# A change to a kernel

A Trainium2 kernel in raw Bass. Each change is traced through the code before it is run; then its result is given, and at the end why.

## The inputs

From the reference program:

~~~python
D_MODEL = 1024
BATCH = 1
SEQ = 256
DEPTH = 2
HEAD_DIM = 64
N_HEADS = 4
BRANCH_WIDTH = N_HEADS * HEAD_DIM
N_BRANCHES = 4
Q_BLOCK = 128
RMS_EPS = 1e-6
DSW_PATTERNS = ((128, 1), (512, 4), (2048, 16))
MLA_Q_RANK = 192
MLA_KV_RANK = 128
MLA_NOPE_DIM = 64
MLA_ROPE_DIM = 32
MLA_V_DIM = 64
ROPE_THETA = 10000.0
NSA_CMP_BLOCK = 32
NSA_CMP_STRIDE = 16
NSA_CMP_HIDDEN = 128
NSA_SEL_BLOCK = 64
NSA_TOP_N = 16
NSA_WINDOW = 512
NSA_KV_DIM = 64
NSA_FORCE_SCORE = 1e9
N_ALIBI_HEADS = 8
D_IN = sum(w for _, w in IN_SPLITS)
N_MIXERS = 2
N_ATTN_LAYERS = (DEPTH + 1) // 2
N_RWKV_LAYERS = DEPTH // 2
DA_HEADS = 8
DA_HEAD_DIM = D_MODEL // (2 * DA_HEADS)
DA_QBLOCK = 128
RMS_EPS_2 = 1e-5
RW_HEAD = 64
RW_HEADS = D_MODEL // RW_HEAD
RW_DECAY_LORA = max(32, int(round(1.8 * D_MODEL ** 0.5 / 32)) * 32)
RW_AAA_LORA = max(32, int(round(1.8 * D_MODEL ** 0.5 / 32)) * 32)
RW_MV_LORA = max(32, int(round(1.3 * D_MODEL ** 0.5 / 32)) * 32)
RW_GN_EPS = 64e-5
MOE_GROUPS = 4
def setup_inputs(seed=0):
    out = dict(first_inputs(seed))
    for name, value in second_inputs(seed + 1).items():
        if name != "x":
            out[name + "_2"] = value
    return out
def setup_inputs(seed=0):
    import zlib
    import numpy as np
    out = dict(_drawn_inputs(seed))
    spreads = {}
    factors = {'mla_q_norm': 7.563,
     'mla_kv_norm': 4.418,
     'nsa_b1': 8.0,
     'nsa_b2': 6.786,
     'b_merge': 8.0,
     'attn_subln_g_2': 6.259,
     'rw_w1_2': 8.0,
     'rw_w2_2': 8.0,
     'rw_a0_2': 5.66,
     'rw_k_k_2': 8.0,
     'rw_k_a_2': 7.034,
     'rw_lnx_g_2': 22.492,
     'rw_lnx_b_2': 24.318,
     'moe_rg_b_2': 8.0,
     'moe_re_b_2': 8.0}
    for name, (base, spread) in spreads.items():
        noise = np.random.default_rng([zlib.crc32(name.encode()), seed]).standard_normal(out[name].shape)
        drawn = base * np.exp(spread * noise) if base else spread * noise
        out[name] = __import__('jax').numpy.asarray(drawn.astype(out[name].dtype))
    for name, factor in factors.items():
        out[name] = (out[name] * factor).astype(out[name].dtype)
    return out
~~~

## The kernel

This version passes the check below. Parts that the changes do not touch are left out, as marked.

~~~python
import math
from contextlib import ExitStack
import numpy as np
import concourse.bass as bass
from concourse import mybir
F = mybir.dt.float32
ALU = mybir.AluOpType
ACT = mybir.ActivationFunctionType
AX = mybir.AxisListType.X
ADD, SUB, MUL, MAX, MIN = ALU.add, ALU.subtract, ALU.mult, ALU.max, ALU.min
P = 128
S = 256
D = 1024
NT = 2
KT = 8
# ... lines 16 to 18 left out
CAP = 32
# ... lines 20 to 24 left out
def tables():
# ... lines 26 to 29 left out
    cnt = np.zeros((S, S))
# ... lines 31 to 36 left out
        for tt in range(NT):
# ... lines 38 to 40 left out
    per_tile("bc", np.stack([np.where(dist >= 0, -sl_c[h] * dist, NEG) for h in HORD]))
# ... lines 42 to 47 left out
    for tt in range(NT):
# ... lines 49 to 58 left out
    out["idn"] = np.eye(P)
    i = np.arange(P)
    out["upp"] = (i[:, None] > i[None, :]).astype(float)
    out["one"] = np.ones((P, P))
    out["hnd32"] = (i[:, None] // 64 == np.arange(32)[None, :]).astype(float)
    out["dnh"] = (i[:, None] % 32 == i[None, :] // 64).astype(float)
    out["hnd"] = (i[:, None] // 64 == np.arange(2)[None, :]).astype(float)
    a, b = i[:, None] % 64, np.arange(64)[None, :]
    out["mlt"] = (a < b).astype(float)
    out["mle"] = (a <= b).astype(float)
    out["m16"] = ((a < b) & (a // 16 == b // 16)).astype(float)
    out["n16"] = ((a > b) & (a // 16 == b // 16)).astype(float)
    out["m32"] = ((a < b) & (a // 16 != b // 16) & (a // 32 == b // 32)).astype(float)
    out["n32"] = ((a > b) & (a // 16 != b // 16) & (a // 32 == b // 32)).astype(float)
    out["m64"] = ((a < b) & (a // 32 != b // 32)).astype(float)
    out["n64"] = ((a > b) & (a // 32 != b // 32)).astype(float)
# ... lines 75 to 81 stand in the diff
FIRST_TABLES = ("ba0", "ba1", "bc0", "bc1", "cm0", "cm1", "st0", "cos", "sin", "upp")
class Done:
    def __init__(self, sem):
        self.sem, self.n, self.at, self.known = sem, 0, {}, False
    def one(self, name=None):
        self.n += 1
# ... lines 88 to 90 left out
    def to(self, count, name=None):
        by, self.n = count - self.n, count
        assert by > 0
        if name is not None:
            self.name(name)
        return self.sem, by
    def name(self, name):
        assert not self.known or self.at[name] == self.n, (name, self.at[name], self.n)
        self.at[name] = self.n
    def __call__(self, name):
        return self.sem, self.at[name] if self.known else 1
    def all(self):
# ... lines 103 to 115 left out
class Slots:
# ... lines 117 to 130 left out
    def last(self, name):
        self.of[name] = len(self.tiles) - 1
        return self.tiles[-1]
    def __call__(self, name):
        return self.tiles[self.of.get(name, 0)]
class Chunks:
    def __init__(self, sems):
        self.sems, self.at = sems, {}
    def landed(self, name):
        k, _, count = self.at.get(name, (0, None, 16))
        return self.sems[k], count
# ... lines 142 to 145 left out
def bc(ap, shape):
    return ap.to_broadcast(shape)
# ... lines 148 to 159 left out
def memory(nc, T, out, ctx):
    m = Memory()
    tabs = tables()
    def sb(name, w, parts=P):
        return ctx.enter_context(nc.sbuf_tensor(name, [parts, w], F))[:, :]
# ... lines 165 to 167 left out
    m.dve, m.act, m.pool, m.pe = Done(sem("dve_done")), Done(sem("act_done")), Done(sem("pool_done")), Done(sem("pe_done"))
    m.engines = (m.dve, m.act, m.pool, m.pe)
    m.ps = Slots([ctx.enter_context(nc.psum_tensor(f"ps{i}", [P, 1024], F))[:, :] for i in range(4)])
    m.ring = [sb(f"ring{i}", SLOT) for i in range(RING)]
    m.w = Chunks([sem(f"ring_landed{i}") for i in range(RING + MORE)])
    m.x_landed, m.consts_landed, m.first_landed = sem("x_landed"), sem("consts_landed"), sem("first_landed")
    m.rows_landed, m.stored = sem("rows_landed"), sem("stored")
    m.n_rows = 0
    m.x = sb("x", 2 * D).rearrange("p (t d) -> p t d", t=NT)
    m.hb = sb("hb", 2 * D).rearrange("p (t d) -> p t d", t=NT)
# ... lines 178 to 189 stand in the diff
    m.tcom = sb("tcom", sum(tabs[k].shape[1] for k in common))
    o = 0
    for k in common:
        tab[k] = m.tcom[:, o:o + tabs[k].shape[1]]
        o += tabs[k].shape[1]
    for t in range(NT):
        tab[f"cz{t}"] = sb(f"cz{t}", tabs[f"cz{t}"].shape[1])
    m.idn = tab["idn"]
    m.vec = sb("vec", T["vecs"].shape[1])
    m.row = sb("row", T["rows"].shape[1])
    m.rw36 = sb("rw36", 2 * KT * 36).rearrange("p (l k n) -> p l k n", l=2, k=KT)
    m.lnr = sb("lnr", 2 * D).rearrange("p (a d) -> p a d", a=2)
# ... lines 202 to 216 left out
        tab[k] = carve(tabs[k].shape[1])
# ... lines 218 to 235 left out
    at[0] = z0
    f.cq = carve(704).rearrange("p (t n) -> p t n", t=NT)
    f.cT = carve(768).rearrange("p (k s) -> p k s", k=3)
    at[0] = z0
    f.blk, f.kcv = carve(960).rearrange("p (q a n) -> p q a n", q=32, a=2), carve(256)
    at[0] = b0
# ... lines 242 to 244 left out
    at[0] = b0
# ... lines 246 to 248 left out
    at[0] = b0 + 512
    f.ob = carve(512).rearrange("p (t n) -> p t n", t=NT)
    f.sp, f.lg = [m.Sb[1], m.Sb[0]], [m.Pb[1], m.Pb[0]]
    at[0] = 0
# ... lines 253 to 259 left out
    at[0] = 0
    e = m.moe = Memory()
    e.acc = m.mT.rearrange("p k s -> p (k s)").rearrange("p (t d) -> p t d", t=NT)
    e.gates, e.sel, e.pos = (carve(64).rearrange("p (t n) -> p t n", t=NT) for _ in range(3))
    e.flag, e.flag2 = (carve(16).bitcast(mybir.dt.int32) for _ in range(2))
    e.pad = carve(1)
    e.xe = [carve(1024) for _ in range(2)]
    e.ogT = [carve(512) for _ in range(2)]
    e.oh = carve(256)
    scratch = at[0]
# ... lines 270 to 280 stand in the diff
    e.lo = carve(72).rearrange("p (t n) -> p t n", t=NT)
    e.ex, e.eq, e.k1, e.k2 = (carve(64).rearrange("p (t n) -> p t n", t=NT) for _ in range(4))
    e.mx, e.gp, e.ix, e.m1, e.m2 = (carve(2) for _ in range(5))
    e.g_oh = carve(8).rearrange("p (t n) -> p t n", t=NT)
    e.em, e.e2 = (carve(64).rearrange("p (t n) -> p t n", t=NT) for _ in range(2))
    at[0] = 0
# ... lines 287 to 289 left out
    r.rT, r.kT, r.kk, r.aT, r.Lc = (big() for _ in range(5))
# ... lines 291 to 294 left out
    mark = at[0]
    r.xx, r.xa, r.lw = (big() for _ in range(3))
    r.xb, r.xc = m.mT, m.hb.rearrange("p t d -> p (t d)").rearrange("p (k s) -> p k s", k=KT)
    r.loT, r.om = carve(256), carve(8)
    r.bT, r.aa = r.aT, r.kk
    at[0] = mark
    r.own = [carve(1024) for _ in range(6)]
    r.mu, r.va = ([carve(16) for _ in range(2)] for _ in range(2))
    r.S = [None, r.st.rearrange("p k n -> p (k n)"), tab["cz1"][:, 0:512], tab["cz1"][:, 512:1024]]
    return m
def tensor_program(t, m):
    pe, act, dve, pool = m.pe, m.act, m.dve, m.pool
    tab, idn, hT, x = m.tab, m.idn, m.hT, m.x
    ps = m.ps
    ps.restart()
    def mm(lst, name=None):
        for n, (o, l, r, first, last) in enumerate(lst):
            i = t.matmul(o, l, r, start=first, stop=last, skip_group_check=True)
            if n == len(lst) - 1:
                i.then_inc(*pe.one(name))
    def mm_to(lst, count, name):
        for n, (o, l, r, first, last) in enumerate(lst):
            i = t.matmul(o, l, r, start=first, stop=last, skip_group_check=True)
            if n == len(lst) - 1:
                i.then_inc(*pe.to(count, name))
    def tr(lst, name=None):
        for n, (o, a, e) in enumerate(lst):
            i = t.transpose(o, a, e)
            if n == len(lst) - 1:
                i.then_inc(*pe.one(name))
    def tile(name, *free):
        p, old = ps.take(name, *free)
        for engine, done in old:
            t.wait_ge(*engine(done))
        return p
# ... lines 330 to 336 left out
    def attn(T, score, vals, *ready):
# ... lines 338 to 350 left out
        def values():
            for i in (1, 0):
                p = tile(f"{T} pv{i}", (dve, f"{T} o{i}"))
                t.wait_ge(*act(f"{T} pt{i}"))
# ... lines 355 to 362 left out
    def first_layer(l):
        f, L = m.first, f"l{l} "
        qT, kT, v, gates = f.qT, f.kT, f.v, []
# ... lines 366 to 368 left out
        def tok_major(name, wn, w, kw, c0, *free):
            p = tile(L + name, *free)
            o = p.rearrange("p (t n) -> p t n", t=NT)
            t.wait_ge(*m.w.landed(L + wn))
            mm(proj_tok(hT, wcols(m.w(L + wn), KT, kw), KT, [o[:, i, 0:w] for i in range(NT)], slice(c0, c0 + w)), L + name)
        def heads_T(name, wn, kw, c0, n, *free):
            p = tile(L + name, *free)
            t.wait_ge(*m.w.landed(L + wn))
            mm(proj_T(wcols(m.w(L + wn), KT, kw), hT, KT,
                      [(p[:, i * 256:(i + 1) * 256], slice(c0 + i * P, c0 + (i + 1) * P)) for i in range(2 * n)]), L + name)
        def fill(n=2):
            for _ in range(n):
# ... lines 381 to 385 left out
                t.wait_ge(*m.w.landed(wn))
# ... lines 387 to 399 left out
        def merge(b):
            wn = L + f"branch{b}"
            w = wcols(m.w(wn), 2, D)
            for half in range(2):
                name = L + f"merge{b}{half}"
                p = tile(name, (dve, name + " out"))
                t.wait_ge(*m.w.landed(wn))
# ... lines 407 to 414 left out
        lst = proj_tok(hT, wcols(m.w(L + "in1"), KT, 512), KT, [o[:, i, :] for i in range(NT)], slice(0, 512))
        t.wait_ge(*m.w.landed(L + "in1"))
# ... lines 417 to 443 left out
        lst = []
# ... lines 445 to 455 left out
        lst = []
# ... lines 457 to 480 left out
        t.wait_ge(*m.w.landed(L + "in4"))
        lst = [(p[:, 0:256], wv[:, k, 0:128], hT[:, k, :], k == 0, k == 7) for k in range(KT)]
# ... lines 483 to 490 left out
        lst = []
# ... lines 492 to 504 left out
        t.wait_ge(*m.w.landed(L + "nsa1"))
# ... lines 506 to 518 left out
        lst = [(p[64 * hh:64 * hh + 64, 0:32], m.w2n[l][:, 0, :], f.hid[:, 0, :], True, True) for hh in range(2)]
# ... lines 520 to 536 left out
        for i in (1, 0):
            p = tile(L + f"n pv{i}", (dve, L + f"n o{i}"))
            t.wait_ge(*act(L + f"n pt{i}"))
# ... lines 540 to 557 left out
        sp, lst = f.sp, []
# ... lines 559 to 569 left out
        lst = []
# ... lines 571 to 583 left out
        for i in range(NT):
            p = tile(L + f"out{i}", (dve, L + f"x{i}"))
            ws = [wcols(m.w(L + f"wout{half}"), KT, 512) for half in range(2)]
            for half in range(2):
                t.wait_ge(*m.w.landed(L + f"wout{half}"))
# ... lines 589 to 597 left out
    def product(n, srcT, i, part, ks):
        name = f"{n} out{i}"
        if ks[0] == 0:
            tile(name, (dve, f"{n} ln{i}"))
            ps.held.add(ps.of[name])
            for half in range(2):
                t.wait_ge(*m.w.landed(f"{n} wo{half}"))
# ... lines 605 to 621 left out
    def diff_attention():
        d = m.diff
        units = [(g, i) for g in range(4) for i in (1, 0)]
        def opened(n, part, *free):
            if part == 0:
                tile(n, *free)
                ps.held.add(ps.of[n])
                t.wait_ge(*m.w.landed(n))
# ... lines 630 to 651 left out
        def back(g, i):
            n = f"da{g}{i} "
            a = (d.Sb, d.S2)[g % 2][i][:, 0:2 * P * (i + 1)]
            p = tile(n + "tr", (act, n + "pt"))
# ... lines 656 to 658 left out
            t.wait_ge(*act(n + "pt"))
# ... lines 660 to 710 left out
    def moe(l):
        e, M = m.moe, f"moe{l} "
# ... lines 713 to 721 left out
        psum = ps.tiles
        pg, pt = psum[2], psum[3]
# ... lines 724 to 735 left out
        for half in range(2):
            gather(psum[0][:, 512 * half:512 * half + 512], half, M + f"first gather{half}")
        t.wait_ge(*dve(M + "0 places"))
        gates_T(psum[1][:, 0:512], M + "first gatesT")
        for pr in range(E // 2):
            N, N0, N1 = M + f"{pr} ", M + f"{pr - 1} ", M + f"{pr + 1} "
            wg, wd = [N + f"gu{q}" for q in range(4)], [N + f"dn{q}" for q in range(2)]
            gv, dv = ([wcols(m.w(w), 2, 2 * D) for w in ws] for ws in (wg, wd))
            before = m.pe.n
# ... lines 745 to 747 left out
            with t.If(many != 0):
                most = t.value_load(e.flag2[0:1, pr:pr + 1], min_val=0, max_val=1)
                with t.If(most != 0):
                    t.wait_ge(*dve(N + "all in"))
                    t.wait_ge(*act(N + "all in"))
                    for w in wg:
                        t.wait_ge(*m.w.landed(w))
                    for a in range(2):
                        bufs = (psum[0], psum[1]) if a else (pg, pt)
                        lst = [(dst[:, n * 256:(n + 1) * 256], gv[k // 2][:, k % 2, a * D + c * 512 + n * P:a * D + c * 512 + (n + 1) * P],
# ... lines 758 to 764 stand in the diff
                    next_four(pr, pg, N + "f ")
                    for w in wd:
                        t.wait_ge(*m.w.landed(w))
                    t.wait_ge(*dve(N + "f hid1"))
                    for a in range(2):
                        h3 = e.hid[a].rearrange("p (k s) -> p k s", k=4)
                        if a:
                            t.wait_ge(*act(N1 + "all in"))
                            t.wait_ge(*dve(N + "f xe"))
                        for i in range(NT):
                            buf = (pg, pt)[i] if a else psum[i]
                            lst = [(buf[:, n * 512:(n + 1) * 512], h3[:, k, i * P:(i + 1) * P],
# ... lines 777 to 823 stand in the diff
                if pr:
                    t.wait_ge(*act(N0 + "s gu"))
                else:
                    t.wait_ge(*act(N + "all in"))
                if pr == 0:
                    t.wait_ge(*dve(M + "first xe"))
                elif pr % 2 == 0:
                    t.wait_ge(*dve(N0 + "s xe"))
                for q in range(4):
# ... lines 833 to 839 stand in the diff
                next_four(pr, pt, N + "s ")
                t.wait_ge(*dve(N + "s hs"))
                for q in range(2):
# ... lines 843 to 856 stand in the diff
        ps.free = [((dve, M + "experts"), (act, M + "experts"))] * 4
        pe.name(M + "end")
        t.wait_ge(*dve(M + "end"))
        t.wait_ge(*act(M + "end"))
    def rwkv():
        r = m.rw
        B = blocks(m)
        for half, n in enumerate(("rw in0", "rw in1")):
            p = tile(n, (dve if half else act, n + " out"))
            tr([(p[:, (k % 4) * 256 + i * P:(k % 4) * 256 + i * P + P], x[:, i, k * P:(k + 1) * P], idn)
                for k in range(4 * half, 4 * half + 4) for i in range(NT)], n)
        def proj(name, ready, src):
            for half in range(2):
                n = f"rw {name}{half}"
                p = tile(n, (act, n))
                t.wait_ge(*m.w.landed(n))
# ... lines 873 to 879 left out
        t.wait_ge(*m.w.landed("rw lora1"))
# ... lines 881 to 884 left out
        for base, n_ in ((0, "lw"), (64, "aT")):
            for half in range(2):
# ... lines 887 to 889 left out
                t.wait_ge(*m.w.landed("rw lora2"))
# ... lines 891 to 900 left out
        lst = [(p[:, 0:256], lv[:, k, 128:256], r.xb[:, k, :], k == 0, k == 7) for k in range(KT)]
# ... lines 902 to 909 left out
        sg = r.xx[:, 2:4, :]
# ... lines 911 to 919 left out
        def values(half):
# ... lines 921 to 923 left out
            t.wait_ge(*m.w.landed(n))
# ... lines 925 to 945 left out
        def tokens(i, n, src):
# ... lines 947 to 950 left out
        t.wait_ge(*dve("rw kk out"))
# ... lines 952 to 955 left out
        for i in range(NT):
            t.wait_ge(*dve(f"rw{i} D out"))
# ... lines 958 to 1088 left out
def vector_program(v, m):
    pe, act, dve, pool = m.pe, m.act, m.dve, m.pool
    tab, x, ps, sml, vcol, rrow = m.tab, m.x, m.ps, m.sml, m.vcol, m.rrow
    def after_own():
        if dve.n:
            v.wait_ge(*dve.all())
    def tt(o, a, b, op, name=None):
        after_own()
        v.tensor_tensor(o, a, b, op).then_inc(*dve.one(name))
    def ts(o, a, s1, s2, op0, op1, name=None):
        after_own()
        if op1 is None:
            v.tensor_scalar(o, a, s1, None, op0).then_inc(*dve.one(name))
        else:
            v.tensor_scalar(o, a, s1, s2, op0, op1).then_inc(*dve.one(name))
    def stt(o, a, s, b, op0, op1, name=None):
        after_own()
        v.scalar_tensor_tensor(out=o, in0=a, scalar=s, in1=b, op0=op0, op1=op1).then_inc(*dve.one(name))
    def red(o, a, op, name=None):
        after_own()
        v.tensor_reduce(o, a, AX, op).then_inc(*dve.one(name))
    def rec(o, a, name=None):
        after_own()
        v.reciprocal(o, a).then_inc(*dve.one(name))
    def cp(o, a, name=None):
        after_own()
        v.tensor_copy(o, a).then_inc(*dve.one(name))
    def ms(o, val, name=None):
        after_own()
        v.memset(o, val).then_inc(*dve.one(name))
# ... lines 1119 to 1166 left out
    def first_layer(l):
# ... lines 1168 to 1172 left out
        def merge(b):
            for half in range(2):
                n = L + f"merge{b}{half}"
                sg = f.sgates[b][:, 1024 * half:1024 * half + 1024]
# ... lines 1177 to 1223 left out
        x1, x2 = qk[:, :, 0:16], qk[:, :, 16:32]
# ... lines 1225 to 1382 left out
    def diff_attention():
# ... lines 1384 to 1395 left out
        def front(g, i):
            n = f"da{g}{i}"
            if g > 1:
                v.wait_ge(*pe(f"da{g - 2}{i} tr"))
# ... lines 1400 to 1448 left out
    def route(l, i):
        e, M = m.moe, f"moe{l} "
        lo, eq, em, e2 = e.lo[:, i], e.eq[:, i], e.em[:, i], e.e2[:, i]
# ... lines 1452 to 1472 left out
        e, M = m.moe, f"moe{l} "
        tt(e.ex[:, :, 0:4], e.lo[:, :, 0:4], bc(e.mx.unsqueeze(2), [P, 2, 4]), SUB)
        tt(e.m2, e.m2, e.m1, SUB, M + "gates in")
    def gates_of(l):
        e, M = m.moe, f"moe{l} "
# ... lines 1478 to 1480 left out
        v.wait_ge(*act(M + "gates exp"))
# ... lines 1482 to 1490 left out
    def moe(l):
        e, M = m.moe, f"moe{l} "
        acc, pos, gates, psum = e.acc, e.pos, e.gates, ps.tiles
        ts(pos, e.sel, -1000.0, 1000.0, MUL, ADD)
        gate_in(l)
        pg, pt = psum[2], psum[3]
        oh4 = e.oh.rearrange("p (t e n) -> p t e n", t=NT, e=4)
        io = tab["ios"][:, 0:CAP]
        def places(four, name=None):
            if four < E // 4:
# ... lines 1501 to 1505 left out
                for q in range(2):
                    og5 = e.og[q].rearrange("p (t h e n) -> p t h e n", t=NT, h=2, e=2)
                    e2 = slice(4 * four + 2 * q, 4 * four + 2 * q + 2)
                    for h in range(2):
                        tt(og5[:, :, h], oh4[:, :, 2 * q:2 * q + 2, :], bc(gates[:, :, e2].unsqueeze(3), [P, 2, 2, CAP]), MUL,
                           name if q and h else None)
        def next_four(pr, buf, way):
            if pr // 2 + 1 < E // 4:
                v.wait_ge(*pe(way + "gather"))
                cp(e.xe[(pr // 2 + 1) % 2][:, 512 * (pr % 2):512 * (pr % 2) + 512], buf[:, 0:512])
                if pr % 2:
                    v.wait_ge(*pe(way + "gatesT"))
                    places(pr // 2 + 2)
            dve.name(way + "xe")
        p = ps(M + "count")
# ... lines 1521 to 1527 stand in the diff
            gates_of(l)
        v.wait_ge(*pe(M + "count"))
        tt(pos, pos, p[:, 0:64].rearrange("p (t n) -> p t n", t=NT), ADD)
        places(0, M + "0 places")
        v.wait_ge(*pool(M + "acc zero"))
        v.wait_ge(*pe(M + "first gather1"))
        cp(e.xe[0][:, 512:1024], psum[0][:, 512:1024], M + "first xe")
        v.wait_ge(*pe(M + "first gatesT"))
        places(1)
        dve.name(M + "0 all in")
        for pr in range(E // 2):
            N, N1 = M + f"{pr} ", M + f"{pr + 1} "
            before = dve.n
# ... lines 1541 to 1543 left out
            with v.If(many != 0):
                most = v.value_load(e.flag2[0:1, pr:pr + 1], min_val=0, max_val=1)
                with v.If(most != 0):
                    for a in range(2):
                        bufs = (psum[0], psum[1]) if a else (pg, pt)
                        v.wait_ge(*act(N + f"f sig{a}"))
                        tt(e.hid[a], e.hid[a], bufs[0], MUL)
                        tt(e.hid[a], e.hid[a], bufs[1], MUL, N + f"f hid{a}")
                    next_four(pr, pg, N + "f ")
                    for a in range(2):
                        for i in range(NT):
                            buf = (pg, pt)[i] if a else psum[i]
                            g = gates[:, i, 2 * pr + a:2 * pr + a + 1]
                            if a and i:
# ... lines 1558 to 1587 stand in the diff
                v.wait_ge(*act(N + "s sig"))
                tt(e.sg, e.sg, g5[:, :, :, 0], MUL)
                tt(e.hs, e.sg, g5[:, :, :, 1], MUL, N + "s hs")
                next_four(pr, pt, N + "s ")
                v.wait_ge(*pe(N + "s back0"))
# ... lines 1593 to 1599 stand in the diff
        v.wait_ge(*pe(M + "end"))
        v.wait_ge(*act(M + "end"))
    def rwkv():
        r = m.rw
        hT, xx, kT, kk, aT, Lc, lw, rT = m.hT, r.xx, r.kT, r.kk, r.aT, r.Lc, r.lw, r.rT
        B = blocks(m)
# ... lines 1606 to 1608 left out
        ts(xx[:, :, 0:1], hT[:, :, 0:1], -1.0, None, MUL, None)
        tt(xx[:, :, 1:S], hT[:, :, 0:S - 1], hT[:, :, 1:S], SUB)
        def mix(i, dst):
            for k in range(KT):
                stt(dst[:, k, :], xx[:, k, :], vcol("mu", 8 * i + k), hT[:, k, :], MUL, ADD, f"rw mix{i}" if k == KT - 1 else None)
# ... lines 1614 to 1620 left out
        v.wait_ge(*act("rw kk"))
# ... lines 1622 to 1631 left out
        for k in range(KT):
            after_own()
            v.tensor_tensor_scan(Lc[:, k, :], tab["rst"], lw[:, k, :], 0.0, MUL, ADD).then_inc(*dve.one())
# ... lines 1635 to 1641 left out
        for n0 in range(0, 4, 2):
            v.wait_ge(*pe(f"rw kk{n0}"))
# ... lines 1644 to 1655 left out
        v.wait_ge(*act("rw e2"))
# ... lines 1657 to 1756 left out
def scalar_program(s, m):
    pe, act, dve = m.pe, m.act, m.dve
    T, tab, x, ps, sml, vcol = m.T, m.tab, m.x, m.ps, m.sml, m.vcol
    def after_own():
        if act.n:
            s.wait_ge(*act.all())
    def fn(o, a, f, name=None, bias=None, scale=1.0, acc=None):
        after_own()
        k = {"scale": scale}
        if bias is not None:
            k["bias"] = bias
        if acc is not None:
            k["accum_out"] = acc
        s.activation(o, a, f, **k).then_inc(*act.one(name))
    def cp(o, a, name=None):
        after_own()
        s.activation(o, a, ACT.Copy).then_inc(*act.one(name))
# ... lines 1774 to 1795 left out
    def first_layer(l):
        f, L, gates = m.first, f"l{l} ", []
# ... lines 1798 to 1817 left out
        def powers(T, was):
            for i in (1, 0):
                if was:
                    s.wait_ge(*pe(f"{was} tr{i}"))
                exps(str(i), T, m.Sb[i], m.Pb[i], P * (i + 1))
        def turned(T):
            for i in (1, 0):
                s.wait_ge(*pe(f"{T} tr{i}"))
# ... lines 1826 to 1873 left out
        for i in (1, 0):
            s.wait_ge(*pe(L + f"s tr{i}"))
            exps(str(i), L + "n", m.Sb[i], m.Pb[i], 32)
        heads_out("d q", ((f.qT, "d qT"),))
        for i in (1, 0):
            s.wait_ge(*pe(L + f"n tr{i}"))
# ... lines 1880 to 1924 left out
    def diff_attention():
# ... lines 1926 to 1943 left out
        def back(g, i):
            n = f"da{g}{i} "
            s.wait_ge(*pe(n + "tr"))
            cp(d.PTb[i][:, 0:2 * P * (i + 1)], ps(n + "tr")[:, 0:2 * P * (i + 1)], n + "pt")
# ... lines 1948 to 1990 left out
    def moe(l):
        e, M = m.moe, f"moe{l} "
        psum = ps.tiles
        g4 = e.ex[:, :, 0:4]
        s.wait_ge(*dve(M + "gates in"))
        fn(g4, g4, ACT.Exp)
        fn(e.m2, e.m2, ACT.Exp, M + "gates exp")
        pg, pt = psum[2], psum[3]
# ... lines 1999 to 2002 left out
        def last(o, a, count, name):
            after_own()
            s.activation(o, a, ACT.Copy).then_inc(*act.to(count, name))
        s.wait_ge(*pe(M + "first gather0"))
        cp(e.xe[0][:, 0:512], psum[0][:, 0:512])
        s.wait_ge(*pe(M + "first gatesT"))
        cp(e.ogT[0], psum[1][:, 0:512])
        act.name(M + "0 all in")
        for pr in range(E // 2):
            N, N1 = M + f"{pr} ", M + f"{pr + 1} "
            before = act.n
# ... lines 2014 to 2016 left out
            with s.If(many != 0):
                most = s.value_load(e.flag2[0:1, pr:pr + 1], min_val=0, max_val=1)
                with s.If(most != 0):
                    for a in range(2):
                        bufs = (psum[0], psum[1]) if a else (pg, pt)
                        s.wait_ge(*pe(N + ("gu3" if a else "f gu0")))
# ... lines 2023 to 2045 stand in the diff
                s.wait_ge(*pe(N + "gu3"))
                cp(e.gu, pg[:, 0:512], N + "s gu")
                s.wait_ge(*pe(N + "s guT"))
# ... lines 2049 to 2055 stand in the diff
        s.wait_ge(*pe(M + "end"))
        s.wait_ge(*dve(M + "end"))
    def rwkv():
        r = m.rw
        B = blocks(m)
        s.wait_ge(*pe("rw in0"))
        cp(m.hT[:, 0:4, :], ps("rw in0").rearrange("p (k s) -> p k s", k=4), "rw in0 out")
        def proj_out(name, dst):
            for half in range(2):
                n = f"rw {name}{half}"
                s.wait_ge(*pe(n))
                cp(dst[:, 4 * half:4 * half + 4, :], ps(n).rearrange("p (k s) -> p k s", k=4), n)
# ... lines 2068 to 2075 left out
        for n_, dst, bias in (("lw", r.lw, "w0"), ("aT", r.aT, "a0")):
# ... lines 2077 to 2083 left out
        ln, sg = r.xx[:, 0:2, :], r.xx[:, 2:4, :]
# ... lines 2085 to 2100 left out
        for half in range(2):
# ... lines 2102 to 2104 left out
        def out(i, n, dst, mark=" out"):
# ... lines 2106 to 2161 left out
def gpsimd_program(g, m):
# ... lines 2163 to 2167 left out
    for l in range(L1):
# ... lines 2169 to 2171 left out
        g.memset(m.first.blk.rearrange("p q a n -> p (q a n)"), 0.0).then_inc(*pool.one(L + "blk zero"))
# ... lines 2173 to 2176 left out
    for l in range(2):
        M = f"moe{l} "
# ... lines 2179 to 2182 left out
        g.memset(m.moe.acc, 0.0).then_inc(*pool.one(M + "acc zero"))
        g.wait_ge(*dve(M + "experts"))
        rows(2 if l == 0 else 5)
        if l == 0:
            g.wait_ge(*dve(M + "end"))
            rows(4)
            for i in range(NT):
                d = blocks(m)[i]
                for src, dst in (("n", "Y"), ("d", "X")):
                    g.wait_ge(*dve(f"rw{i} {src}"))
                    if pool.n:
                        g.wait_ge(*pool.all())
                    g.tensor_tensor(u3(d[dst]), u3(d[src]), bc(m.tab["i64"].unsqueeze(1), [P, 16, 64]), ADD).then_inc(
# ... lines 2196 to 2198 left out
def sync_program(y, m):
# ... lines 2200 to 2211 left out
        m.w.at[name] = (k, ring[k], 16 * count[k])
# ... lines 2213 to 2217 left out
    def pieces(name, freed, *parts):
        k = slot(name, freed)
        for dst, src in parts:
            count[k] += 1
            y.dma_start(dst(ring[k]), src).then_inc(m.w.sems[k], 16)
        landing(k, name)
    def first_tables():
        n = 0
        for dst, src in ((m.row, T["rows"]), (m.tfirst, T["tfirst"]), (m.tab["cz0"], T["cz0"]), (m.tab["cz1"], T["cz1"])):
            y.dma_start(dst, src).then_inc(m.first_landed, 16)
# ... lines 2228 to 2231 left out
        for l in range(L1):
            for dst, src in ((m.w_uq[l][:, 0], T["mla_w_uq"][l, 0:P]), (m.w_uq[l][0:64, 1], T["mla_w_uq"][l, P:192]),
                             (m.w_ukv[l], T["mla_w_ukv"][l]), (m.w2n[l], T["nsa_w2"][l].rearrange("a p n -> p a n")),
                             (m.posT[l], T["pos"][l])):
                y.dma_start(dst, src).then_inc(m.first_landed, 16)
# ... lines 2237 to 2273 left out
        for half in range(2):
# ... lines 2275 to 2278 left out
    for half in range(2):
        cols(f"da wo{half}", T["attn_w_o_2"][0], 512 * half, 512, "da out0")
    def experts(l, was):
        M = f"moe{l} "
# ... lines 2283 to 2285 left out
        for pr in range(E // 2):
# ... lines 2287 to 2294 left out
    for half in range(2):
# ... lines 2296 to 2299 left out
    for half in range(2):
        cols(f"rw r{half}", wr[0], 512 * half, 512, f"rw r{half}")
    for half in range(2):
# ... lines 2303 to 2307 left out
    for half in range(2):
# ... lines 2309 to 2362 left out
    return np.concatenate(out, axis=2).reshape(*lead, P, -1)
# ... lines 2364 to 2417 left out
~~~

## The check

Each version is built for the chip and then run in the instruction-level simulator with its race detector on. The run must end, and the outputs must be finite and agree with the reference within bounds. A version can fail by a data race, a semaphore race, a deadlock, NaN or inf, wrong values, a read of memory that it has not written, or a refusal by the build. The simulator fills memory that was never written with NaN and refuses most reads of bytes that still belong to an earlier tile.

## Change 1, to the kernel above

~~~diff
--- before.py
+++ after.py
@@ -75,7 +75,7 @@
     out["mgt"] = (a > b).astype(float)
     out["i64"] = (a == b).astype(float)
     out["rog"] = np.tile(1000.0 - np.arange(4.0), (P, 1))
-    out["ios"] = np.tile(np.arange(64.0), (P, 1))
+    out["ios"] = np.tile(np.arange(96.0), (P, 1))
     out["roe"] = np.tile(1000.0 - np.arange(32.0), (P, 1))
     out["rst"] = np.tile((np.arange(S) % 64 != 0).astype(float), (P, 1))
     return {k: np.ascontiguousarray(v, np.float32) for k, v in out.items()}
@@ -178,12 +178,12 @@
     m.hT = sb("hT", 2 * D).rearrange("p (k s) -> p k s", k=KT)
     m.mT = sb("mT", 2 * D).rearrange("p (k s) -> p k s", k=KT)
     m.small, m.small_at, m.small_next = sb("small", 256), {}, 0
-    arena = m.arena = sb("arena", 21900)
+    arena = m.arena = sb("arena", 21868)
     at = [0]
     def carve(w):
         a = arena[:, at[0]:at[0] + w]
         at[0] += w
-        assert at[0] <= 21900, at[0]
+        assert at[0] <= 21868, at[0]
         return a
     tab = m.tab = {}
     common = [k for k in tabs if k not in FIRST_TABLES and k[0:2] != "cz"]
@@ -270,11 +270,13 @@
     e.gu, e.yb = carve(512), carve(512)
     e.hs, e.sg = (carve(256).rearrange("p (k a n) -> p k a n", k=4, a=2) for _ in range(2))
     e.hid = [m.hb[:, a, :] for a in range(2)]
-    e.x2 = m.hb[:, 0, 0:512].rearrange("p (k e n) -> p k e n", k=KT, e=2)
-    e.gu2, e.yb2 = m.hb[:, 0, 512:1024], m.hb[:, 1, 0:512]
-    e.hs2, e.sg2 = (m.hb[:, 1, 512 + 256 * i:768 + 256 * i].rearrange("p (k a n) -> p k a n", k=4, a=2) for i in range(2))
+    e.x2 = m.hb[:, 0, :]
+    e.gu2, e.yb2 = [tab["cz0"], tab["cz1"][:, 0:512]], [m.hb[:, 1, 0:512], tab["cz1"][:, 512:1024]]
+    own = [m.hb[:, 1, 512 + 256 * i:768 + 256 * i] for i in range(2)] + [carve(256), tab["cz1"][:, 0:256]]
+    e.hs2, e.sg2 = ([b.rearrange("p (k a n) -> p k a n", k=4, a=2) for b in own[i::2]] for i in range(2))
     long_ = m.lnr.rearrange("p a d -> p (a d)")
-    e.oh2, e.og2, e.ogT2 = long_[:, 0:128], long_[:, 512:768], long_[:, 1024:1280]
+    e.oh2 = long_[:, 0:256]
+    e.og2, e.ogT2 = ([long_[:, o + 256 * i:o + 256 + 256 * i] for i in range(2)] for o in (512, 1024))
     e.og = [long_[:, 1536 + 256 * i:1792 + 256 * i] for i in range(2)]
     e.lent = [carve(SLOT) for _ in range(MORE)]
     at[0] = scratch
@@ -758,7 +760,7 @@
                                 hT[:, k, :], k == 0, k == KT - 1)
                                for c, dst in enumerate(bufs) for n in range(4) for k in range(KT)]
                         if a:
-                            mm_to(lst, before + 11, N + "gu3")
+                            mm_to(lst, before + 14, N + "gu3")
                         else:
                             mm(lst, N + "f gu0")
                     t.wait_ge(*dve(N + "f hid0"))
@@ -777,47 +779,89 @@
                                     dv[k // 2][:, k % 2, a * D + n * 512:a * D + (n + 1) * 512], k == 0, k == 3)
                                    for n in range(2) for k in range(4)]
                             if a and i:
-                                mm_to(lst, before + 30, N + "out")
+                                mm_to(lst, before + 44, N + "out")
                             else:
                                 mm(lst, N + f"f down{a}{i}")
                     t.wait_ge(*dve(N1 + "all in"))
                 with t.Else():
                     pe.n = before
                     four, q2 = pr // 2 % 2, pr % 2
+                    x2 = e.x2.rearrange("p (k r e n) -> p k r e n", k=KT, r=2, e=2)
+                    xs = [e.xe[four].rearrange("p (k e n) -> p k e n", k=KT, e=4)[:, :, 2 * q2:2 * q2 + 2], x2[:, :, 0], x2[:, :, 1]]
+                    hs, yb = (e.hs, *e.hs2), (e.yb, *e.yb2)
+                    ogT = (e.ogT[four][:, 256 * q2:256 * q2 + 256], *e.ogT2)
+                    pgu = (pg[:, 0:512], pg[:, 512:1024], psum[0][:, 0:512])
+                    pdn = (pg[:, 0:512], pg[:, 512:1024], psum[0][:, 0:512])
+                    def gu_round(r, q):
+                        return [(pgu[r][64 * a + 32 * c:64 * a + 32 * c + 32, :], xs[r][:, 2 * q + kk, a, :],
+                                 gv[q][:, kk, a * D + c * 512:a * D + (c + 1) * 512], q + kk == 0, q == 3 and kk == 1)
+                                for kk in range(2) for a in range(2) for c in range(2)]
+                    def dn_round(r, q):
+                        return [(pdn[r][64 * n + 32 * a:64 * n + 32 * a + 32, :], hs[r][:, 2 * q + kk, a, :],
+                                 dv[q][:, kk, a * D + n * 512:a * D + (n + 1) * 512], q + kk == 0, q + kk == 2)
+                                for kk in range(2) for n in range(2) for a in range(2)]
+                    if pr:
+                        t.wait_ge(*act(N0 + "s gu"))
+                    else:
+                        t.wait_ge(*act(N + "all in"))
+                    if pr == 0:
+                        t.wait_ge(*dve(M + "first xe"))
+                    elif pr % 2 == 0:
+                        t.wait_ge(*dve(N0 + "s xe"))
+                    for q in range(2):
+                        t.wait_ge(*m.w.landed(wg[q]))
+                        mm(gu_round(0, q))
                     t.wait_ge(*dve(N + "m places"))
                     t.wait_ge(*act(N + "all in"))
-                    xs = [e.xe[four].rearrange("p (k e n) -> p k e n", k=KT, e=4)[:, :, 2 * q2:2 * q2 + 2], e.x2]
-                    hs, yb = (e.hs, e.hs2), (e.yb, e.yb2)
-                    ogT = (e.ogT[four][:, 256 * q2:256 * q2 + 256], e.ogT2)
-                    lst = [(psum[1][:, k * 64:(k + 1) * 64], x[:, i, k * P:(k + 1) * P], e.oh2[:, i * 64:(i + 1) * 64], i == 0, i == 1)
-                           for k in range(KT) for i in range(NT)]
-                    lst += [(psum[1][:, 512 + i * P:512 + (i + 1) * P], e.og2[:, i * P:(i + 1) * P], idn, True, True) for i in range(NT)]
-                    mm(lst, N + "m tokens")
-                    t.wait_ge(*act(N + "m x"))
+                    for half in range(2):
+                        mm([(psum[1][:, k * P:(k + 1) * P], x[:, i, k * P:(k + 1) * P], e.oh2[:, i * P:(i + 1) * P], i == 0, i == 1)
+                            for k in range(4 * half, 4 * half + 4) for i in range(NT)], N + f"m tokens{half}")
+                    tr([(pt[:, (2 * r + i) * P:(2 * r + i + 1) * P], e.og2[r][:, i * P:(i + 1) * P], idn)
+                        for r in range(2) for i in range(NT)], N + "m placesT")
                     for q in range(4):
                         t.wait_ge(*m.w.landed(wg[q]))
-                        mm_to([(pg[64 * a + 32 * c:64 * a + 32 * c + 32, 512 * r:512 * r + 512], xs[r][:, 2 * q + kk, a, :],
-                                gv[q][:, kk, a * D + c * 512:a * D + (c + 1) * 512], q + kk == 0, q == 3 and kk == 1)
-                               for kk in range(2) for r in range(2) for a in range(2) for c in range(2)], before + 8 + q, N + f"gu{q}")
-                    t.wait_ge(*act(N + "m gu"))
-                    tr([(psum[0][:, (4 * r + k) * P:(4 * r + k + 1) * P], g[:, k * P:(k + 1) * P], idn)
-                        for r, g in enumerate((e.gu, e.gu2)) for k in range(4)], N + "m guT")
+                        if q == 0:
+                            t.wait_ge(*act(N + "m x"))
+                        if q == 2:
+                            t.wait_ge(*dve(N + "m x"))
+                        if q < 3:
+                            mm_to([o for r in range(1 if q < 2 else 0, 3) for o in gu_round(r, q)], before + 8 + q, N + f"gu{q}")
+                    for r in range(3):
+                        if r < 2:
+                            mm(gu_round(r, 3), N + f"m gu{r}")
+                        else:
+                            mm_to(gu_round(r, 3), before + 14, N + "gu3")
+                    dst = (psum[0][:, 512:1024], psum[1][:, 0:512], psum[1][:, 512:1024])
+                    for r, g in enumerate((e.gu, *e.gu2)):
+                        t.wait_ge(*(dve if r == 1 else act)(N + f"m gu{r} out"))
+                        tr([(dst[r][:, k * P:(k + 1) * P], g[:, k * P:(k + 1) * P], idn) for k in range(4)], N + f"m guT{r}")
                     next_four(pr, pt, N + "m ")
-                    t.wait_ge(*dve(N + "m hs"))
                     for q in range(2):
                         t.wait_ge(*m.w.landed(wd[q]))
-                        mm_to([(psum[1][64 * n + 32 * a:64 * n + 32 * a + 32, 512 * r:512 * r + 512], hs[r][:, 2 * q + kk, a, :],
-                                dv[q][:, kk, a * D + n * 512:a * D + (n + 1) * 512], q + kk == 0, q + kk == 2)
-                               for kk in range(2) for r in range(2) for n in range(2) for a in range(2)], before + 20 + q, N + f"dn{q}")
-                    t.wait_ge(*act(N1 + "all in"))
-                    for i, buf in enumerate((psum[0], pg)):
-                        lst = [(buf[:, n * 512:(n + 1) * 512], ogT[r][64 * n:64 * n + 64, i * P:(i + 1) * P], yb[r][64 * n:64 * n + 64, :],
-                                r == 0, r == 1) for r in range(2) for n in range(2)]
-                        if i:
-                            mm_to(lst, before + 30, N + "out")
-                        else:
-                            mm(lst, N + "m back0")
-                    t.wait_ge(*dve(N1 + "all in"))
+                        for r in range(3):
+                            if q == 0:
+                                t.wait_ge(*dve(N + f"m hs{r}"))
+                            if q == 0 and r == 2:
+                                mm_to(dn_round(r, q), before + 26, N + "dn0")
+                            elif q == 0:
+                                mm(dn_round(r, q))
+                            elif r < 2:
+                                mm(dn_round(r, q), N + f"m dn{r}")
+                            else:
+                                mm_to(dn_round(r, q), before + 32, N + "dn1")
+                    for i, buf in enumerate((psum[1], psum[0])):
+                        for r in range(3):
+                            if i == 0:
+                                t.wait_ge(*(dve if r == 1 else act)(N + f"m yb{r}" if r < 2 else N1 + "all in"))
+                            lst = [(buf[:, n * 512:(n + 1) * 512], ogT[r][64 * n:64 * n + 64, i * P:(i + 1) * P], yb[r][64 * n:64 * n + 64, :],
+                                    r == 0, r == 2) for n in range(2)]
+                            if r < 2:
+                                mm(lst)
+                            elif i:
+                                mm_to(lst, before + 44, N + "out")
+                            else:
+                                mm(lst, N + "m back0")
+                    t.wait_ge(*dve(N + "m xe"))
             with t.Else():
                 pe.n = before
                 xp = e.xe[pr // 2 % 2].rearrange("p (k e n) -> p k e n", k=KT, e=4)
@@ -833,7 +877,7 @@
                     t.wait_ge(*m.w.landed(wg[q]))
                     mm_to([(pg[64 * a + 32 * c:64 * a + 32 * c + 32, 0:512], xp[:, 2 * q + kk, 2 * (pr % 2) + a, :],
                             gv[q][:, kk, a * D + c * 512:a * D + (c + 1) * 512], q + kk == 0, q == 3 and kk == 1)
-                           for kk in range(2) for a in range(2) for c in range(2)], before + 8 + q, N + f"gu{q}")
+                           for kk in range(2) for a in range(2) for c in range(2)], before + (8, 9, 10, 14)[q], N + f"gu{q}")
                 t.wait_ge(*dve(N + "all in"))
                 t.wait_ge(*act(N + "s gu"))
                 tr([(psum[0][:, k * P:(k + 1) * P], e.gu[:, k * P:(k + 1) * P], idn) for k in range(4)], N + "s guT")
@@ -843,14 +887,14 @@
                     t.wait_ge(*m.w.landed(wd[q]))
                     mm_to([(psum[0][64 * n + 32 * a:64 * n + 32 * a + 32, 512:1024], e.hs[:, 2 * q + kk, a, :],
                             dv[q][:, kk, a * D + n * 512:a * D + (n + 1) * 512], q + kk == 0, q + kk == 2)
-                           for kk in range(2) for n in range(2) for a in range(2)], before + 20 + q, N + f"dn{q}")
+                           for kk in range(2) for n in range(2) for a in range(2)], before + 26 + 6 * q, N + f"dn{q}")
                 t.wait_ge(*act(N1 + "all in"))
                 ogT = e.ogT[pr // 2 % 2][:, 256 * (pr % 2):256 * (pr % 2) + 256]
                 for i, buf in enumerate((psum[1], psum[0])):
                     lst = [(buf[:, n * 512:(n + 1) * 512], ogT[64 * n:64 * n + 64, i * P:(i + 1) * P], e.yb[64 * n:64 * n + 64, :],
                             True, True) for n in range(2)]
                     if i:
-                        mm_to(lst, before + 30, N + "out")
+                        mm_to(lst, before + 44, N + "out")
                     else:
                         mm(lst, N + "s back0")
         ps.restart()
@@ -1521,7 +1565,7 @@
         def behind_oh():
             cnt, cnt2 = sml(M + "cnt", 16), sml(M + "cnt2", 16)
             red(cnt, p[:, 64:96].rearrange("p (q a) -> p q a", a=2), MAX, M + "count")
-            ts(cnt2, cnt, 2 * CAP + 0.5, None, ALU.is_gt, None)
+            ts(cnt2, cnt, 3 * CAP + 0.5, None, ALU.is_gt, None)
             cp(e.flag2, cnt2)
             ts(cnt, cnt, CAP + 0.5, None, ALU.is_gt, None)
             cp(e.flag, cnt, M + "flags")
@@ -1558,30 +1602,39 @@
                                 v.wait_ge(*pe(N + "out"))
                                 after_own()
                                 v.scalar_tensor_tensor(out=acc[:, i, :], in0=buf, scalar=g, in1=acc[:, i, :],
-                                                       op0=MUL, op1=ADD).then_inc(*dve.to(before + 20, N1 + "all in"))
+                                                       op0=MUL, op1=ADD).then_inc(*dve.to(before + 26, N1 + "all in"))
                             else:
                                 v.wait_ge(*pe(N + f"f down{a}{i}"))
                                 stt(acc[:, i, :], buf, g, acc[:, i, :], MUL, ADD)
                 with v.Else():
                     dve.n = before
                     e2 = slice(2 * pr, 2 * pr + 2)
-                    oh24 = e.oh2.rearrange("p (t e n) -> p t e n", t=NT, e=2)
-                    og25 = e.og2.rearrange("p (t h e n) -> p t h e n", t=NT, h=2, e=2)
-                    io2 = tab["ios"][:, CAP:2 * CAP]
-                    tt(oh24, bc(pos[:, :, e2].unsqueeze(3), [P, 2, 2, CAP]), bc(io2.unsqueeze(1).unsqueeze(1), [P, 2, 2, CAP]), ALU.is_equal)
-                    for h in range(2):
-                        tt(og25[:, :, h], oh24, bc(gates[:, :, e2].unsqueeze(3), [P, 2, 2, CAP]), MUL, N + "m places" if h else None)
-                    v.wait_ge(*act(N + "m sig"))
-                    for r, (sg, hs) in enumerate(((e.sg, e.hs), (e.sg2, e.hs2))):
-                        g5 = psum[0][:, 512 * r:512 * r + 512].rearrange("p (k a c n) -> p k a c n", k=4, a=2, c=2)
+                    oh25 = e.oh2.rearrange("p (t r e n) -> p t r e n", t=NT, r=2, e=2)
+                    for r in range(2):
+                        io2 = tab["ios"][:, CAP * (r + 1):CAP * (r + 2)]
+                        tt(oh25[:, :, r], bc(pos[:, :, e2].unsqueeze(3), [P, 2, 2, CAP]), bc(io2.unsqueeze(1).unsqueeze(1), [P, 2, 2, CAP]), ALU.is_equal)
+                    for r in range(2):
+                        og25 = e.og2[r].rearrange("p (t h e n) -> p t h e n", t=NT, h=2, e=2)
+                        for h in range(2):
+                            tt(og25[:, :, h], oh25[:, :, r], bc(gates[:, :, e2].unsqueeze(3), [P, 2, 2, CAP]), MUL, N + "m places" if r and h else None)
+                    v.wait_ge(*pe(N + "m tokens1"))
+                    cp(e.x2[:, 512:1024], psum[1][:, 512:1024], N + "m x")
+                    v.wait_ge(*pe(N + "m gu1"))
+                    cp(e.gu2[0], pg[:, 512:1024], N + "m gu1 out")
+                    src = (psum[0][:, 512:1024], psum[1][:, 0:512], psum[1][:, 512:1024])
+                    for r, (sg, hs) in enumerate(((e.sg, e.hs), *zip(e.sg2, e.hs2))):
+                        g5 = src[r].rearrange("p (k a c n) -> p k a c n", k=4, a=2, c=2)
+                        v.wait_ge(*act(N + f"m sig{r}"))
                         tt(sg, sg, g5[:, :, :, 0], MUL)
-                        tt(hs, sg, g5[:, :, :, 1], MUL, N + "m hs" if r else None)
+                        tt(hs, sg, g5[:, :, :, 1], MUL, N + f"m hs{r}")
                     next_four(pr, pt, N + "m ")
+                    v.wait_ge(*pe(N + "m dn1"))
+                    cp(e.yb2[0], pg[:, 512:1024], N + "m yb1")
                     v.wait_ge(*pe(N + "m back0"))
-                    tt(acc[:, 0, :], acc[:, 0, :], psum[0], ADD)
+                    tt(acc[:, 0, :], acc[:, 0, :], psum[1], ADD)
                     v.wait_ge(*pe(N + "out"))
                     after_own()
-                    v.tensor_tensor(acc[:, 1, :], acc[:, 1, :], pg, ADD).then_inc(*dve.to(before + 20, N1 + "all in"))
+                    v.tensor_tensor(acc[:, 1, :], acc[:, 1, :], psum[0], ADD).then_inc(*dve.to(before + 26, N1 + "all in"))
             with v.Else():
                 dve.n = before
                 g5 = psum[0][:, 0:512].rearrange("p (k a c n) -> p k a c n", k=4, a=2, c=2)
@@ -1593,7 +1646,7 @@
                 tt(acc[:, 0, :], acc[:, 0, :], psum[1], ADD)
                 v.wait_ge(*pe(N + "out"))
                 after_own()
-                v.tensor_tensor(acc[:, 1, :], acc[:, 1, :], psum[0], ADD).then_inc(*dve.to(before + 20, N1 + "all in"))
+                v.tensor_tensor(acc[:, 1, :], acc[:, 1, :], psum[0], ADD).then_inc(*dve.to(before + 26, N1 + "all in"))
         dve.name(M + "experts")
         layer_norm(M, lambda i: acc[:, i, :], 2 if l == 0 else 5, (0, 1), lambda i: M + f"ln{i}")
         dve.name(M + "end")
@@ -2023,23 +2076,28 @@
                         s.wait_ge(*dve(N + "f hid0" if a else N + "all in"))
                         fn(e.hid[a], bufs[0], ACT.Sigmoid, N + f"f sig{a}")
                     next_four(pr, pg, N + "f ")
-                    last(e.pad[0:1], tab["one"][0:1, 0:1], before + 12, N1 + "all in")
+                    last(e.pad[0:1], tab["one"][0:1, 0:1], before + 15, N1 + "all in")
                 with s.Else():
                     act.n = before
-                    s.wait_ge(*pe(N + "m tokens"))
-                    cp(e.x2, psum[1][:, 0:512].rearrange("p (k e n) -> p k e n", k=KT, e=2))
-                    cp(e.ogT2, psum[1][:, 512:768], N + "m x")
+                    s.wait_ge(*pe(N + "m tokens0"))
+                    cp(e.x2[:, 0:512], psum[1][:, 0:512], N + "m x")
+                    s.wait_ge(*pe(N + "m placesT"))
+                    cp(e.ogT2[0], pt[:, 0:256])
+                    cp(e.ogT2[1], pt[:, 256:512])
+                    s.wait_ge(*pe(N + "m gu0"))
+                    cp(e.gu, pg[:, 0:512], N + "m gu0 out")
                     s.wait_ge(*pe(N + "gu3"))
-                    cp(e.gu, pg[:, 0:512])
-                    cp(e.gu2, pg[:, 512:1024], N + "m gu")
-                    s.wait_ge(*pe(N + "m guT"))
-                    for r, sg in enumerate((e.sg, e.sg2)):
-                        g5 = psum[0][:, 512 * r:512 * r + 512].rearrange("p (k a c n) -> p k a c n", k=4, a=2, c=2)
-                        fn(sg, g5[:, :, :, 0], ACT.Sigmoid, N + "m sig" if r else None)
+                    cp(e.gu2[1], psum[0][:, 0:512], N + "m gu2 out")
+                    src = (psum[0][:, 512:1024], psum[1][:, 0:512], psum[1][:, 512:1024])
+                    for r, sg in enumerate((e.sg, *e.sg2)):
+                        g5 = src[r].rearrange("p (k a c n) -> p k a c n", k=4, a=2, c=2)
+                        s.wait_ge(*pe(N + f"m guT{r}"))
+                        fn(sg, g5[:, :, :, 0], ACT.Sigmoid, N + f"m sig{r}")
                     next_four(pr, pt, N + "m ")
+                    s.wait_ge(*pe(N + "m dn0"))
+                    cp(e.yb, pg[:, 0:512], N + "m yb0")
                     s.wait_ge(*pe(N + "dn1"))
-                    cp(e.yb, psum[1][:, 0:512])
-                    last(e.yb2, psum[1][:, 512:1024], before + 12, N1 + "all in")
+                    last(e.yb2[1], psum[0][:, 0:512], before + 15, N1 + "all in")
             with s.Else():
                 act.n = before
                 g5 = psum[0][:, 0:512].rearrange("p (k a c n) -> p k a c n", k=4, a=2, c=2)
@@ -2049,7 +2107,7 @@
                 fn(e.sg, g5[:, :, :, 0], ACT.Sigmoid, N + "s sig")
                 next_four(pr, pt, N + "s ")
                 s.wait_ge(*pe(N + "dn1"))
-                last(e.yb, psum[0][:, 512:1024], before + 12, N1 + "all in")
+                last(e.yb, psum[0][:, 512:1024], before + 15, N1 + "all in")
         act.name(M + "experts")
         layer_norm(M, (0, 1))
         act.name(M + "end")
~~~

### Trace

1. Hunks in order.
   - `ios` grows to 96 columns and the arena shrinks by 32 columns.
   - `e.x2`, `e.gu2`, `e.yb2`, `e.hs2`, `e.sg2`, `e.oh2`, `e.og2` and `e.ogT2` take new places in `hb`, `cz0`, `cz1`, `lnr` and one `carve(256)`.
   - PE counts move: `gu3` to +14, `dn0`/`dn1` to +26/+32, `out` to +44.
   - The PE middle branch now runs three rounds of 32 tokens over all four PSUM tiles.
   - The short and full branches get the same milestone counts.
   - The upper flag threshold becomes `3 * CAP + 0.5`.
   - The DVE middle branch is rewritten and its final count is +26.
   - The ACT middle branch is rewritten and its final count is +15.

2. Space. The table adds 32 columns and the arena gives back 32, so the total of these allocations is unchanged. The MoE carve before `scratch` is 192+32+1+2048+1024+256 = 3553. With `gu`, `yb`, `hs` and `sg` it is 5089, and with the new piece 5345. `SLOT` and `MORE` are left out. A slot must hold 8*512 = 4096 columns, and with four lent slots the sum would be 21729, below 21868. The other arena layouts are not fully printed.

3. Aliases.
   - `own[0::2]` is `hb1[512:768]` and the new carve, used as `hs2`.
   - `own[1::2]` is `hb1[768:1024]` and `cz1[0:256]`, used as `sg2`.
   - `og2` is 512:768 and 768:1024, `ogT2` is 1024:1280 and 1280:1536, `og` starts at 1536, and `oh2` ends at 256. These are disjoint.
   - `sg2[1]` overlaps `gu2[1]`. Is it overwritten while PE reads it? ACT writes it after `s.wait_ge(*pe(N + f"m guT{r}"))` with r = 2, and that transpose is the last reader of `gu2[1]`. In the next pair ACT rewrites `gu2[1]` after `gu3`. PE has then passed `m places`, which DVE issues after its old reads of `sg2[1]`. Closed.

4. Are `cz0` and `cz1` still needed as tables? `r.S` already takes both halves of `cz1` for the state in `rwkv`, so the mask in `cz1` is dead there. The width of `cz0` must be 512 for `cp(e.gu2[0], pg[:, 512:1024])`. Its line is left out; a mask over four heads and 128 keys would give 512, against 1024 for `cz1`. No printed line contradicts this. The MoE end waits order these scratch uses before later work.

5. PE counts in the middle branch.
   - Early rounds reach 1 and 2, tokens 3 and 4, and `placesT` 5.
   - `gu0` is 8, `gu1` 9, `gu2` 10, `m gu0` 11, `m gu1` 12 and `gu3` 14.
   - The transposes give 15 to 17, and a gather plus gatesT would give 19.
   - The `dn` rounds give 20 and 21, then `dn0` is 26, followed by 27, 28 and `dn1` at 32.
   - Back gives 33, 34, 35, 36 and 37, then `out` at 44.
   
   Every `to` moves forward. In the short branch 8, 9, 10, 14, 15, about 17, 26, 32, 33 and 44 also rise. The full branch goes 1, 14, about 16, then three downs, then 44. Can a ring slot be freed early? `gu0` at 8 comes after all three rounds of q = 0, and the count before it is only 5. `dn0` at 26 comes after r = 2. Closed.

6. DVE counts: `m places` 6, `m x` 7, `m gu1 out` 8, `m hs2` 14. One copy plus one comparison and four products in `places` reach 20. `m yb1` is then 21, the first sum 22, and the final 26. The missing lines of `places` would need four more increments to break the assertion. ACT: `m x` 1, ogT2 2 and 3, `m gu0 out` 4, `m gu2 out` 5, sigmoids 6 to 8, `next_four`, `m yb0`, then 15. Room remains.

7. Early gate rounds. PE writes `pg[0:512]` before `m places`. For a previous short pair, `act(N0 + "s gu")` proves the copy out of `pg` done. For a previous middle pair that wait is weak, since its count 1 is now `m x`. However, that pair's back matmuls waited on `m yb0`, `m yb1` and `N1 + "all in"` of ACT, which are the last readers of `pg`. A full pair ended with DVE `N1 + "all in"`. For `xe` at even pairs the new end wait `dve(N + "m xe")` covers both the copy and `places`. The removed `N1` DVE wait protected `psum[0]` and `psum[1]`. The next middle pair waits for `m places`, and the short and full branches wait for DVE `all in`, before touching them. Closed.

8. Banks: `psum[0]` = 0,1, `psum[1]` = 2,3, `pg` = 4,5, `pt` = 6,7.
   - ACT copies bank 2 after `tokens0` while PE fills bank 3.
   - DVE copies bank 3 after `tokens1` while PE uses bank 6.
   - ACT reads bank 4 after `m gu0` while PE is on bank 5. DVE reads 5 while PE is on 0.
   - ACT reads 0 while guT0 goes to bank 1.
   - guT1 and guT2 reuse 2 and 3 after `m x` of both engines.
   - `next_four` reuses bank 6 after `m gu0 out`, which follows both `ogT2` copies.
   - `dn` reuses 4, 5 and 0 after the three `gu` outs.
   - Back writes 2,3 after `m hs2`, then 0,1 after ACT's final copy of bank 0.
   
   No conflict in these.

9. Accumulation bits. Each gate or down round writes four distinct quadrants of its own bank, with start only at `q + kk == 0`. Round 0 pauses in bank 4 between q = 1 and q = 2, and the intervening matmuls write banks 2, 3, 6, 5 and 0. The Trainium skill's PSUM page limits a start flag's clearing to the bank and quadrants written, so the partial sum survives. Back starts at r = 0 in each bank and adds r = 1 and 2. The two 64-row groups go to different banks.

10. Layouts. `oh2` is `(t r e n)` with 128 columns per t, as `e.oh2[:, i * P:(i + 1) * P]` needs. `x2` is `(k r e n)` with 128 per k, and its halves hold k 0..3 and 4..7. The waits before q = 0 and q = 2 match those halves. The `ios` slices are 32:64 and 64:96, so positions up to 95 are served and larger counts go to the full branch. `ogT2[r]` rows 64h + 32e + n match the `yb` rows 64n + 32a.

11. Cycle? PE guT1 needs DVE's `gu1` copy, which needs only `m gu1`. DVE hs needs ACT's sigmoid, which needs guT. DVE's `next_four` follows hs2, and PE issues its gather before waiting for any hs. `yb0` needs `m dn0`, `yb1` needs `m dn1`, and back follows both. No cycle is visible.

12. No fault was found in the printed lines. The riskiest access is the early write to `pg[0:512]` after a middle pair, closed by the `yb` waits before that pair's back matmuls. The remaining doubt is the width of `cz0`, the other arena carves and the hidden lines of `next_four`. A pass is forecast.

Verdict before the run: it passes the check (chance of passing: 82 in 100).

### Result

The version passed the check. It also gave the right result on a Trainium2 chip.

## Why change 1 passed

A near version failed with a data race:

~~~text
PsumBankConflict: PSUM bank conflict (core 0): PE WRITE(ps1) and the earlier DVE READ(ps1) both use PSUM bank 2, partitions 0-31, and nothing orders them: the earlier instruction is DVE instruction #595 and engine PE is only synchronized with DVE instructions through #594.
Prior Instruction I-28620 : DVE TensorTensor wait:S[dve_done]>=816 out=[dt.float32@hb_set+1792:[[2048, 128], [1, 256]]] in=[dt.float32@hb_set+1792:[[2048, 128], [1, 256]], dt.float32@ps1_set:[[1024, 128], [64, 8], [1, 32]]] op=AluOpType.mult  update:S[dve_done]++1
[cut]
~~~

From that version to this one:

~~~diff
--- before.py
+++ after.py
@@ -792,5 +792,5 @@
                     ogT = (e.ogT[four][:, 256 * q2:256 * q2 + 256], *e.ogT2)
                     pgu = (pg[:, 0:512], pg[:, 512:1024], psum[0][:, 0:512])
-                    pdn = (psum[1][:, 0:512], psum[1][:, 512:1024], pg[:, 0:512])
+                    pdn = (pg[:, 0:512], pg[:, 512:1024], psum[0][:, 0:512])
                     def gu_round(r, q):
                         return [(pgu[r][64 * a + 32 * c:64 * a + 32 * c + 32, :], xs[r][:, 2 * q + kk, a, :],
@@ -850,5 +850,5 @@
                             else:
                                 mm_to(dn_round(r, q), before + 32, N + "dn1")
-                    for i, buf in enumerate((psum[0], psum[1])):
+                    for i, buf in enumerate((psum[1], psum[0])):
                         for r in range(3):
                             if i == 0:
@@ -1630,10 +1630,10 @@
                     next_four(pr, pt, N + "m ")
                     v.wait_ge(*pe(N + "m dn1"))
-                    cp(e.yb2[0], psum[1][:, 512:1024], N + "m yb1")
+                    cp(e.yb2[0], pg[:, 512:1024], N + "m yb1")
                     v.wait_ge(*pe(N + "m back0"))
-                    tt(acc[:, 0, :], acc[:, 0, :], psum[0], ADD)
+                    tt(acc[:, 0, :], acc[:, 0, :], psum[1], ADD)
                     v.wait_ge(*pe(N + "out"))
                     after_own()
-                    v.tensor_tensor(acc[:, 1, :], acc[:, 1, :], psum[1], ADD).then_inc(*dve.to(before + 26, N1 + "all in"))
+                    v.tensor_tensor(acc[:, 1, :], acc[:, 1, :], psum[0], ADD).then_inc(*dve.to(before + 26, N1 + "all in"))
             with v.Else():
                 dve.n = before
@@ -2096,7 +2096,7 @@
                     next_four(pr, pt, N + "m ")
                     s.wait_ge(*pe(N + "m dn0"))
-                    cp(e.yb, psum[1][:, 0:512], N + "m yb0")
+                    cp(e.yb, pg[:, 0:512], N + "m yb0")
                     s.wait_ge(*pe(N + "dn1"))
-                    last(e.yb2[1], pg[:, 0:512], before + 15, N1 + "all in")
+                    last(e.yb2[1], psum[0][:, 0:512], before + 15, N1 + "all in")
             with s.Else():
                 act.n = before
~~~

The easiest place to break is the first down round, because PE starts it while DVE is still working on rounds 1 and 2. At `q == 0, r == 0` PE has waited only for `m hs0`. DVE then still reads bank 2 (`psum[1][:, 0:512]`) for round 1 and bank 3 for round 2.

The line that keeps it right is `pdn = (pg[:, 0:512], pg[:, 512:1024], psum[0][:, 0:512])`. Those banks were last read by the `m gu0 out`, `m gu1 out` and `m gu2 out` copies, and PE waited for each before that round's transposes, so for all three before the down rounds. `psum[1]` is next written by the back matmuls, after PE's wait for `m hs2`.

The near version put round 0 in `psum[1][:, 0:512]`. Its message names a DVE multiply at `hb_set+1792`, which is 1024 + 768, so `e.sg2[0]` in round 1. That multiply reads ps1, bank 2. PE was synchronized only through #594, likely round 0's `hs` product, and the reader is #595.

The deciding rule comes from the message, and the Trainium skill's PSUM page agrees: two engines on one bank and quadrant must be ordered.

The trace in hindsight. The forecast was right. Step 8 decided it: "`dn` reuses 4, 5 and 0 after the three `gu` outs", and back writes 2,3 after `m hs2`. Step 12 instead ranked the early `pg[0:512]` write as riskiest; the near run shows the down-round destination was the tighter place.

Step 7 is false in "`N1 + "all in"` of ACT, which are the last readers of `pg`": that copy reads `psum[0][:, 0:512]`, bank 0. Only `m yb0` and `m yb1` read `pg`, so its conclusion stands. Step 7 is also wrong that the removed `N1` DVE wait protected `psum[0]` and `psum[1]`: in the old code the back matmuls wrote `psum[0]` and `pg`. The new code puts them in `psum[1]` and `psum[0]`, and the later waits that step 7 names do cover those two. The counts in steps 2, 5 and 6 recount correctly.

Steps 2, 4 and 6 rested on left-out lines (`SLOT`, `MORE`, the `cz0` width, part of `places`). The build and run settle that space and counts fit.

To carry over. When a pipelined kernel splits one wait into per-round waits, check for each round's PSUM destination that the wait already passed covers the last reader of that bank, including readers belonging to later rounds.
